# A change to a kernel

A Trainium2 kernel in raw Bass. Each change is traced through the code before it is run; then its result is given, and at the end why.

## The inputs

From the reference program:

~~~python
D_MODEL = 1024
BATCH = 1
SEQ = 256
DEPTH = 2
CHUNK = 64
D_MIX = D_MODEL
CONV_GROUPS = 8
CONV_GROUP_DIM = 64
W_CONV = CONV_GROUPS * CONV_GROUP_DIM
CONV_K = 3
LRU_HEADS = 8
LRU_HEAD_DIM = 64
W_LRU = LRU_HEADS * LRU_HEAD_DIM
LRU_CONV_K = 4
RG_C = 8.0
D_IN_TOT = 3 * W_CONV + 2 * W_LRU
D_FF = 3584
N_EXPERTS = 8
TOP_K = 2
N_DENSE = (DEPTH + 1) // 2
N_MOE = DEPTH // 2
EPS = 1e-6
RMS_EPS = 1e-6
SSD_WIDTH = D_MODEL
SSD_HEAD_DIM = 64
SSD_HEADS = SSD_WIDTH // SSD_HEAD_DIM
SSD_GROUPS = 2
SSD_HEADS_PER_GROUP = SSD_HEADS // SSD_GROUPS
SSD_STATE = 64
SSD_CONV = 4
SSD_CHUNK = 128
SSD_CONV_DIM = SSD_WIDTH + 2 * SSD_GROUPS * SSD_STATE
GLA_HEADS = 8
GLA_VALUE_WIDTH = D_MODEL
GLA_KEY_WIDTH = D_MODEL // 2
GLA_HEAD_K = GLA_KEY_WIDTH // GLA_HEADS
GLA_HEAD_V = GLA_VALUE_WIDTH // GLA_HEADS
GLA_GATE_RANK = 16
GLA_GATE_NORMALIZER = 16.0
GLA_CHUNK = 64
EVEN_IN_WIDTH = sum(EVEN_SPLITS)
EVEN_MIX_WIDTH = SSD_WIDTH + GLA_VALUE_WIDTH
MOBA_HEADS = 16
def setup_inputs(seed=0):
    out = dict(first_inputs(seed))
    for name, value in second_inputs(seed + 1).items():
        if name != "x":
            out[name + "_2"] = value
    return out
def setup_inputs(seed=0):
    import zlib
    import numpy as np
    out = dict(_drawn_inputs(seed))
    spreads = {}
    factors = {'lru_ba': 8.0,
     'lru_bx': 8.0,
     'even_conv_b_2': 4.085,
     'even_ssd_norm_2': 4.984,
     'even_gate_b_2': 3.949,
     'even_gla_norm_2': 7.942,
     'odd_norm_2': 8.0,
     'final_norm_2': 2.727}
    for name, (base, spread) in spreads.items():
        noise = np.random.default_rng([zlib.crc32(name.encode()), seed]).standard_normal(out[name].shape)
        drawn = base * np.exp(spread * noise) if base else spread * noise
        out[name] = jnp.asarray(drawn.astype(out[name].dtype))
    for name, factor in factors.items():
        out[name] = (out[name] * factor).astype(out[name].dtype)
    return out
~~~

## The kernel

This version passes the check below. Parts that the changes do not touch are left out, as marked.

~~~python
from contextlib import ExitStack
import concourse.bass as bass
from concourse import mybir
F32 = mybir.dt.float32
F32R = mybir.dt.float32r
I32 = mybir.dt.int32
BF16 = mybir.dt.bfloat16
ALU = mybir.AluOpType
ACT = mybir.ActivationFunctionType
AX_X = mybir.AxisListType.X
P = 128
D = 1024
S = 256
NT = S // P
KD = D // P
# ... lines 16 to 18 left out
NG = FF // GW
NE = 8
NJ0 = 6
NJMAX = 9
RAW, SPL = 6, 3
# ... lines 24 to 27 left out
U_MOE = U_LRU1 + 14
U_SSD = U_MOE + 12 * NG
# ... lines 30 to 33 left out
C_FNORM, C_FE = 79, 88
R0, R1 = 120, 87
XR = 2
STORED = 4
SLOTS = 6
FEAT = ((0, 1024), (1024, 1024), (2048, 1024), (3072, 512))
STEPS = len(FEAT)
# ... lines 41 to 43 left out
def step_units(steps):
    gate, up, down, at = [], [], [], 0
    for n in range(steps):
# ... lines 47 to 50 left out
        if n:
            m = FEAT[(n - 1) % STEPS][1] // S
            down.append(range(at, at + m))
            at += m
    down.append(range(at, at + FEAT[-1][1] // S))
    assert down[-1].stop == steps // STEPS * JU
    return gate, up, down
# ... lines 58 to 64 stand in the diff
    for j, count, _ in RUNS:
        gate, up, down = UNITS[count]
        for n in range(len(gate) + 1):
            for part, table in (("g", gate), ("u", up), ("d", None)):
# ... lines 69 to 71 left out
                here = (j, n, part)
# ... lines 73 to 78 left out
                    f += 1
    assert f == len(PHASES) and done == STATIC
# ... lines 81 to 87 stand in the diff
            order += [("B", 4 * ahead[a] + i) for i in range(4)]
    assert len(order) == STATIC + 4 * len(PHASES) and all(k == "A" for k, _ in order[-RAW:])
    return order
ORDER = load_order()
# ... lines 92 to 96 left out
def build(nc, a, out):
    with ExitStack() as ctx:
# ... lines 99 to 101 left out
        def sem(name):
            if name not in made:
                made[name] = ctx.enter_context(nc.semaphore(name))
            return made[name]
# ... lines 106 to 108 left out
        X = sb("X", [P, NT, D])
# ... lines 110 to 117 left out
        with nc.sbuf_tensor("gb", [P, 4096], F32) as gb:
# ... lines 119 to 123 left out
        ustr = sb("ustr", [P, P])
        ones = sb("ones", [P, P])
# ... lines 126 to 132 left out
        RB = sb("RB", [P, S])
        LTM = sb("ltm", [P, NE * NE])
# ... lines 135 to 141 stand in the diff
            for s in shape:
                n *= s
            v = A[:, o:o + n]
            return v if len(shape) == 1 else v.rearrange(
                "p (a b) -> p a b" if len(shape) == 2 else "p (a b c) -> p a b c",
                **dict(zip("abc", shape)))
# ... lines 148 to 153 left out
        H = 8224
        HTOK = ar(H, NT, D)
# ... lines 156 to 175 left out
        CH, MX, SMX = ar(832, NT, NE), ar(848, NT), ar(852, NT)
        OV, OVR, SEL = ar(868, NE), ar(876, NE), ar(884, NE)
        T16, T8 = ar(900, NT, NE), ar(920, NE)
# ... lines 179 to 185 stand in the diff
        CNT, CNX, IDX, CAP = ar(4680, NE), ar(4688, NE), ar(4696, NE), ar(4704, NE)
        G6, SELJ, PRD = ar(4712, 6, 6), ar(4748, 6, 6), ar(4784, 6, 6)
        T8X, CBX, NAT = ar(4820, NT, NE), ar(4836, NT, NE), ar(4852, NT, NE)
        T5, C5, V5, H5, F5, S5, W5, RT = (ar(4868 + 12 * i, NT, SLOTS) for i in range(8))
        YACC, HBC = HTOK[:, 0, :], HTOK[:, 1, :]
# ... lines 191 to 199 left out
        def load_wait(k, d):
            if isinstance(d, int) and 0 <= k - U_MOE < len(ORDER):
                kind, i = ORDER[k - U_MOE]
# ... lines 203 to 232 left out
        def _(sp):
            def fetch(k, d, src):
# ... lines 235 to 237 left out
                dst = raw[:, k % RAW, :]
                if len(src.shape) == 3:
                    dst = dst.rearrange("p (k n) -> p k n", k=src.shape[1])
# ... lines 241 to 252 left out
            def rows(o, src, pat):
                src = src.rearrange(pat, p=P)
                par(gb[o:o + src.shape[0], 2176:2304], src)
            def gate_weights():
                sp.wait_ge(sem("bd_zero"), 1)
                for l in range(2):
                    for m, w in enumerate((a["lru_wa"], a["lru_wx"])):
                        for r in range(2):
                            dst = gb[64 * r:64 * r + 64, 1024 * l + 512 * m:1024 * l + 512 * (m + 1)]
# ... lines 262 to 333 left out
                    sp.wait_ge(sem("router_made"), 2)
# ... lines 335 to 345 left out
            sp.wait_ge(sem("router_made"), 4)
# ... lines 347 to 379 left out
        def _(pool):
            steps = [0]
            s_pool = sem("pool_step")
            def link(ins):
                steps[0] += 1
                ins.then_inc(s_pool, 1)
                pool.wait_ge(s_pool, steps[0])
# ... lines 387 to 392 left out
            link(pool.affine_select(out=ustr[:, :], in_=ones[:, :], compare_op=ALU.is_gt, fill=0.0,
                                    base=0, pattern=[[1, P]], channel_multiplier=-1))
# ... lines 395 to 400 left out
            link(pool.affine_select(out=bdm[:, 64:128], in_=bdm[:, 64:128], compare_op=ALU.is_ge, fill=0.0,
                                    base=-64, pattern=[[0, 64]], channel_multiplier=1))
# ... lines 403 to 430 left out
                pool.memset(COMB[:, :, 9:14], 0.0).then_inc(sem("m_ylo"), 2 * STORED + 1)
# ... lines 432 to 434 left out
                pool.wait_ge(sem("r_step"), 4)
# ... lines 436 to 453 left out
                pool.tensor_copy(tab[:, 6:12], IDX[:, 2:8]).then_inc(sem("router_made"), 1)
# ... lines 455 to 459 left out
                pool.tensor_scalar(POS[:, :, 12:14], T8X[:, :, 6:8], -1.0, None, ALU.add).then_inc(sem("router_made"), 1)
            def overflow():
# ... lines 462 to 473 left out
                pool.wait_ge(sem("r_step"), 5)
# ... lines 475 to 490 left out
                pool.tensor_copy(tab[:, 0:6], TF[:, 0:6]).then_inc(sem("router_made"), 1)
            def two_rows():
                def total6(o, x):
# ... lines 494 to 502 stand in the diff
                link(pool.tensor_tensor(V5, V5, S5, ALU.mult))
# ... lines 504 to 507 left out
                link(pool.tensor_tensor(F5, V5, S5, ALU.subtract))
# ... lines 509 to 534 stand in the diff
                if k == 6:
                    pool.wait_ge(sem("s_xs"), 2)
# ... lines 537 to 545 left out
                if k == 3:
# ... lines 547 to 549 left out
                    pool.tensor_tensor(HTOK[:, 0, :], X[:, 0, :], BG, ALU.mult).then_inc(sem("router_made"), 1)
# ... lines 551 to 568 left out
        def _(act):
            steps = [0]
            s_act = sem("act_step")
            def link(ins):
                steps[0] += 1
                ins.then_inc(s_act, 1)
                act.wait_ge(s_act, steps[0])
            def split(u):
                c, d = u
                if c >= U_END and not isinstance(d, int):
                    return
                k = raw_at(u)
                act.wait_ge(w_loaded[k % RAW], plus(16 * (k // RAW + 1), 16, d))
                if c >= SPL or not isinstance(d, int):
                    act.wait_ge(w_used, plus(c - SPL + 1, 6, d))
                for h in range(2):
                    n = slice(h * UW // 2, (h + 1) * UW // 2)
                    act.activation(hi_of(u)[:, n], raw[:, k % RAW, n], ACT.Copy).then_inc(w_hi, 1)
            def after(c, d=0, n=1):
                for i in range(n):
                    split((c + i + SPL, d))
            def rows(o, src, pat):
                src = src.rearrange(pat, p=P)
                act.dma_start(A[o:o + src.shape[0], 0:128], src).then_inc(s_par, 16)
# ... lines 593 to 601 left out
            act.activation(A[:, 7200:8224], X[:, 0, :], ACT.Square, accum_out=ssq[:, 0:1]).then_inc(sem("ssq_a"), 1)
# ... lines 603 to 605 left out
            def load_gain(src):
                act.dma_start(BG, src.partition_broadcast(P)).then_inc(s_bg, 16)
            X0 = (5, 8)
            RAW_NORM = {1: 0, 2: 1, 3: 2, 4: 3, 7: 4}
            def turn_raw(n, gain, base=0):
                for c in range(KD):
                    act.wait_ge(sem("c_turned"), KD * n + (c | 1) + 1)
                    act.activation(hhi[:, S * c:S * (c + 1)], ps[:, base + c // 2, (c % 2) * S:(c % 2 + 1) * S], ACT.Copy,
                                   scale=gain(c)).then_inc(sem("c_hi"), 1)
# ... lines 615 to 633 left out
            def gcol(t, o):
                return lambda c: PT[:, t, o + c:o + c + 1]
# ... lines 636 to 735 left out
                act.wait_ge(sem("r_step" if i else "router_made"), 1)
                act.activation(hhi[:, 1024 * i:1024 * (i + 1)], HTOK[:, i, :], ACT.Copy, scale=rst[:, i:i + 1]).then_inc(sem("htok_hi"), 1)
            load_gain(a["norm_final"])
            act.wait_ge(sem("r_step"), 3)
# ... lines 740 to 745 left out
            def gath_hi(k):
                for h in range(2):
                    act.wait_ge(sem("m_gth"), plus(h + 1, 2, k))
                    act.activation(XEh[:, 1024 * h:1024 * (h + 1)], ps[:, 4 * h:4 * h + 2, :].rearrange("p b n -> p (b n)"),
                                   ACT.Copy).then_inc(sem("m_xhi"), gathers(k, h))
            def silu_e(j, n):
                w = FEAT[n % STEPS][1]
                if n or not isinstance(j, int) or j:
                    act.wait_ge(sem("m_h"), plus(n, STEPS, j))
                act.activation(MSG[:, 0:w], ps[:, 0:w // 512, :].rearrange("p b n -> p (b n)"), ACT.Silu).then_inc(sem("m_silu"), 1)
            def ht_hi(j, n):
                w = FEAT[n % STEPS][1]
                act.wait_ge(sem("m_tr"), plus(n + 1, STEPS, j))
                act.activation(HTh[:, 0:w], ps[:, 4:4 + w // 512, :].rearrange("p b n -> p (b n)"), ACT.Copy).then_inc(sem("m_hthi"), 1)
            def small_gath(half):
                act.wait_ge(sem("h_turned"), NG + half + 1)
# ... lines 762 to 769 stand in the diff
                    act.wait_ge(sem("h_turned"), NG + g + 3)
                    act.activation(HBC[:, 0:w], ps[:, 6:6 + w // 512, :].rearrange("p b n -> p (b n)"), ACT.Copy).then_inc(sem("h_evicted"), 1)
                f = PHASE_AT.get(here, (None,))[0]
                if f is not None and PHASES[f][0] == "g" and LAST_HALF[f]:
                    w = FEAT[PHASES[f][1]][1]
                    act.wait_ge(b_used, 4 * (f + 1))
                    act.activation(HBC[:, 0:w], ps[:, 6:6 + w // 512, :].rearrange("p b n -> p (b n)"), ACT.Silu).then_inc(sem("h_evicted"), 1)
            def y_hi(j, last):
                for h in range(2):
                    if h:
                        used(*last)
                    else:
                        act.wait_ge(sem("y_half"), plus(1, 1, j))
                    act.activation(Yh[:, 512 * h:512 * (h + 1)], ps[:, 2 + h, :], ACT.Copy).then_inc(sem("m_yhi"), 1)
# ... lines 784 to 791 stand in the diff
                for n in range(len(gate)):
                    early = 2 if n == 1 else 0
                    after(u0 + gate[n][0], d, early)
# ... lines 795 to 810 left out
                    if n == STEPS:
                        used(u0 + down[n - 1][-1], d)
                        outs[0]()
                    if n and not loop:
                        small((j, n, "d"))
                if following is not None:
                    gath_hi(following)
                if len(outs) == 1:
                    y_hi(j, (u0 + down[-1][-1], d))
                    after(u0 + down[-1][0], d, 2)
                else:
                    after(u0 + down[-1][0], d)
                    used(u0 + down[-1][-1], d)
                    outs[-1]()
                    after(u0 + down[-1][-1], d)
                if not loop:
# ... lines 827 to 831 left out
            act.wait_ge(sem("router_made"), 4)
# ... lines 833 to 1048 left out
            act.activation(A[:, 7200:8224], X[:, 0, :], ACT.Square, accum_out=ssq[:, 0:1]).then_inc(sem("ssq_a"), 1)
            for h in range(2):
                act.wait_ge(sem("x_ready"), XR + 1 + h)
                act.activation(A[:, 7200 - 1024 * h:7712 - 1024 * h], X[:, 1, 512 * h:512 * (h + 1)], ACT.Square, accum_out=ssq[:, 1 + h:2 + h]).then_inc(sem("ssq_a"), 1)
            for i in range(NT):
                act.wait_ge(sem("rstd"), 10 + i)
                act.wait_ge(sem("x_gain"), i + 1)
                act.activation(HTOK[:, i, 0:512], XO[:, i, 0:512], ACT.Copy, scale=rst[:, i:i + 1]).then_inc(sem("res_a"), 1)
        @block.vector
        def _(dve):
            steps = [0]
            s_dve = sem("dve_step")
            def link(ins):
                steps[0] += 1
                ins.then_inc(s_dve, 1)
                dve.wait_ge(s_dve, steps[0])
            def tt(o, x, y, op):
                return dve.tensor_tensor(o, x, y, op)
            def split(u):
                c, d = u
                if c >= U_END and not isinstance(d, int):
                    return
                k = raw_at(u)
                for h in range(2):
                    n = slice(h * UW // 2, (h + 1) * UW // 2)
                    dve.wait_ge(w_hi, plus(2 * c + h + 1, 12, d))
                    dve.tensor_tensor(lo_of(u)[:, n], raw[:, k % RAW, n], hi_of(u)[:, n].bitcast(F32), ALU.subtract).then_inc(w_lo, 1)
            def after(c, d=0, n=1):
                for i in range(n):
                    split((c + i + SPL, d))
# ... lines 1079 to 1091 left out
            def ssq_of(k, src, junk):
                if k == 0:
                    dve.wait_ge(s_x, 16)
                dve.tensor_tensor_reduce(junk, src, src, 1.0, 0.0, ALU.mult, ALU.add, ssq[:, 1:2]).then_inc(sem("ssq_v"), 1)
            def normed(k, src):
                dve.wait_ge(sem("rstd"), k + 1)
                for i in range(NT):
                    dve.tensor_scalar(HTOK[:, i, :], src[:, i, :], rst[:, i:i + 1], None, ALU.mult).then_inc(sem("h_ready"), 1)
# ... lines 1100 to 1108 left out
            def gcol(t, o):
                return lambda c: PT[:, t, o + c:o + c + 1]
            def residual_halves(n, last, d=0, step=2, bank=4):
                for i in range(NT):
                    for h in range(2):
                        if i + h < 2:
                            dve.wait_ge(sem("proj_half"), 2 * (n - (n > 3)) + i + 1)
                        else:
                            used(last, d)
                        ins = tt(X[:, i, 512 * h:512 * (h + 1)], X[:, i, 512 * h:512 * (h + 1)], ps[:, bank + step * i + h, :], ALU.add)
                        ins.then_inc(sem("x_half"), 1)
            def turn_raw(n, gain, base=0):
                for c in range(KD):
                    dve.wait_ge(sem("c_hi"), KD * (n - (n > 2)) + (c | 1) + 1)
                    dve.scalar_tensor_tensor(hlo[:, S * c:S * (c + 1)], ps[:, base + c // 2, (c % 2) * S:(c % 2 + 1) * S], gain(c),
                                             hhi[:, S * c:S * (c + 1)].bitcast(F32), ALU.mult, ALU.subtract).then_inc(sem("c_lo"), 1)
            def spread(k):
                dve.wait_ge(sem("rb"), k)
                link(dve.tensor_copy(RB[:, :], ps[:, 7, 0:S]))
            def residual(last, d=0, bank=4):
# ... lines 1129 to 1252 left out
                ins.then_inc(sem("h_joined"), 1)
# ... lines 1254 to 1286 left out
            for c in (2, 3, 6, 7):
                dve.wait_ge(sem("c_turned"), KD * 2 + (c | 1) + 1)
# ... lines 1289 to 1292 left out
            tt(HTOK[:, 1, :], X[:, 1, :], BG, ALU.mult).then_inc(sem("r_step"), 1)
            def low_rows(i):
                n = slice(1024 * i, 1024 * (i + 1))
                dve.wait_ge(sem("htok_hi"), i + 1)
                dve.scalar_tensor_tensor(hlo[:, n], HTOK[:, i, :], rst[:, i:i + 1], hhi[:, n].bitcast(F32), ALU.mult, ALU.subtract).then_inc(sem("htok_lo"), 1)
# ... lines 1298 to 1301 left out
            SR = srt[:, 0:512].rearrange("p (i s) -> p i s", i=NT)
            ST = srt[:, 512:768]
            SB = srt[:, 1024:1408].rearrange("p (i s) -> p i s", i=3)
            Yh, Yl = yb[:, 0:1024], yb[:, 1024:2048]
            MSG, MHF = ar(6176, 1024), ar(7200, 1024)
# ... lines 1307 to 1313 stand in the diff
            link(tt(e3(GT3), other, own, ALU.is_gt))
            link(tt(e3(EQ3), other, own, ALU.is_equal))
# ... lines 1316 to 1318 left out
            dve.tensor_scalar(CH, T16, 2.0, None, ALU.is_lt).then_inc(sem("r_step"), 1)
            link(dve.tensor_reduce(MX, L, AX_X, ALU.max))
            tt(EX, L, MX.unsqueeze(2).to_broadcast([P, NT, NE]), ALU.subtract).then_inc(sem("r_step"), 1)
            dve.wait_ge(sem("rstd"), 4)
            low_rows(0)
            dve.wait_ge(sem("r_step"), 2)
# ... lines 1325 to 1331 left out
            dve.tensor_copy(CNT, R[:, 2, :]).then_inc(sem("r_step"), 1)
# ... lines 1333 to 1337 left out
            tt(NAT, EX, MX.unsqueeze(2).to_broadcast([P, NT, NE]), ALU.mult).then_inc(sem("r_step"), 1)
# ... lines 1339 to 1352 left out
            def ht_lo(j, n):
                w = FEAT[n % STEPS][1]
                dve.wait_ge(sem("m_hthi"), plus(n + 1, STEPS, j))
                tt(HTl[:, 0:w], ps[:, 4:4 + w // 512, :].rearrange("p b n -> p (b n)"), HTh[:, 0:w].bitcast(F32),
                   ALU.subtract).then_inc(sem("m_htlo"), 1)
            def hid(j, n):
                w = FEAT[n % STEPS][1]
                dve.wait_ge(sem("m_silu"), plus(n + 1, STEPS, j))
                tt(MHF[:, 0:w], MSG[:, 0:w], ps[:, 4:4 + w // 512, :].rearrange("p b n -> p (b n)"), ALU.mult).then_inc(sem("m_h"), 1)
            def scatter(k):
                dve.wait_ge(sem("m_sct"), k)
                for i in range(NT):
                    for h in range(2):
                        ins = dve.scalar_tensor_tensor(X[:, i, 512 * h:512 * (h + 1)], ps[:, 6 * i + h, :], JC[:, i:i + 1],
                                                       X[:, i, 512 * h:512 * (h + 1)], ALU.mult, ALU.add)
                ins.then_inc(sem("m_sev"), 1)
            def weights_of(j):
                dve.tensor_copy(JC, COMB[:, :, bass.ds(j, 1)].rearrange("p i o -> p (i o)"))
            def y_lo(j):
                for h in range(2):
# ... lines 1373 to 1386 stand in the diff
                    for s in range(2):
                        ins = dve.tensor_scalar(SB[:, i, 64 * s:64 * (s + 1)], iot[:, 0:64], POS[:, i % 2, 12 + s:13 + s], None, ALU.is_equal)
                ins.then_inc(sem("h_joined"), 1)
            def small(here):
# ... lines 1391 to 1393 left out
                kind, g, _ = PHASES[f]
                dve.wait_ge(b_used, 4 * (f + 1))
                if kind == "u":
                    w = FEAT[g][1]
# ... lines 1398 to 1407 stand in the diff
                    early = 2 if n == 1 else 0
                    after(u0 + gate[n][0], d, early)
# ... lines 1410 to 1430 stand in the diff
                    if n == 2 and following is not None:
                        onehot(following, dve.snap(j + 1) if loop else j + count)
                    if n == len(gate) - 1:
                        after(u0 + down[n - 1][0], d, 2)
                        ht_lo(j, n)
                        after(u0 + down[n - 1][2], d, 2)
                    elif n:
                        after(u0 + down[n - 1][0], d, len(down[n - 1]))
                    if n and not loop:
                        small((j, n, "d"))
                if following is not None:
                    gath_lo(following)
                if placed is not None:
                    y_lo(j)
                after(u0 + down[-1][0], d, 2)
                if not loop:
                    small((j, len(gate), "d"))
            gath_lo(G0)
            run(0, U_MOE, 0, 2, G0 + 1)
            run(2, U_MOE + 2 * JU, 0, 2, G0 + 2)
# ... lines 1451 to 1458 stand in the diff
            dn = dve.snap(njobs * NG - 2 * NG)
            for h in range(2):
                dve.wait_ge(sem("m_sct"), plus(h, 1, njobs))
                for i in range(NT):
                    dve.scalar_tensor_tensor(X[:, i, 512 * h:512 * (h + 1)], ps[:, 4 + 2 * i + h, :], JC[:, i:i + 1],
                                             X[:, i, 512 * h:512 * (h + 1)], ALU.mult, ALU.add).then_inc(sem("x_half"), 1)
            turn_raw(3, gcol(1, C_FE))
            dve.wait_ge(sem("x_half"), 16)
            ssq_of(4, X[:, 1, :], HTOK[:, 1, :])
            XP, CVV = ar(0, 10, 259), ar(2592, 10, S)
            link(dve.memset(XP[:, :, 0:3], 0.0))
            dve.wait_ge(sem("rstd"), 5)
            dve.wait_ge(s_bg, 32)
            dve.wait_ge(sem("c_turned"), KD * 4)
# ... lines 1473 to 1556 left out
            def state(n):
# ... lines 1558 to 1560 left out
                for r in range(2):
                    pr = slice(64 * r, 64 * r + 64)
# ... lines 1563 to 1770 left out
        def _(pe):
# ... lines 1772 to 1851 left out
            def turn_raw(n, i, h, base=0):
                pe.wait_ge(sem("x_half"), 4 * n + (2 * h + i if n == 3 else 2 * i + h) + 1)
                for c in range(4 * h, 4 * h + 4):
                    o = (c % 2) * S + P * i
                    ins = pe.transpose(ps[:, base + c // 2, o:o + P], X[:, i, P * c:P * (c + 1)], ident[:, :])
                    if i == 1:
                        ins.then_inc(sem("c_turned"), 1)
# ... lines 1859 to 1925 left out
            def down(u, q, first=False, last=False, o=0):
# ... lines 1927 to 1930 left out
                pe.wait_ge(sem("h_joined"), g + 1)
# ... lines 1932 to 1965 left out
            for k in range(KD):
                pe.wait_ge(sem("r_fv" if k & 2 else "r_fa"), 2 * (k // 4) + k % 2 + 1)
                for i in range(NT):
                    ins = pe.matmul(ps[:, 6 + i, 0:NE], hTf[:, k, P * i:P * (i + 1)], WR[:, k, :], start=k == 0, stop=k == KD - 1)
            ins.then_inc(sem("r_ps"), 1)
# ... lines 1971 to 1978 stand in the diff
            TKh = hhi[:, :].rearrange("p (i n) -> p i n", i=NT)
# ... lines 1980 to 1982 left out
            SR = srt[:, 0:512].rearrange("p (i s) -> p i s", i=NT)
            ST = srt[:, 512:768].rearrange("p (i t) -> p i t", i=NT)
            SB = srt[:, 1024:1408]
# ... lines 1986 to 2000 left out
                    ins.then_inc(sem("m_gth"), gathers(k, h))
            def small_gather(half):
                if half:
                    pe.wait_ge(sem("h_evicted"), NG + 1)
                else:
                    pe.wait_ge(sem("h_joined"), NG + 1)
                for i in range(NT):
                    for c in range(4 * half, 4 * half + 4):
                        o = ps[:, 6 + c % 4 // 2, S * (c % 2):S * (c % 2 + 1)]
                        m = SB[:, P * i:P * i + S]
                        pe.matmul(o, TKh[:, i, P * c:P * (c + 1)], m, start=i == 0 and c % 2 == 0, stop=False)
                        ins = pe.matmul(o, TKl[:, i, P * c:P * (c + 1)], m, start=False, stop=i == 1 and c % 2 == 1)
                ins.then_inc(sem("h_turned"), 1)
# ... lines 2014 to 2020 left out
            def small_in(f, g, h):
                width = FEAT[g][1]
                ks = UW // width
                for i in range(2):
                    got = small_units(f, i)
                    for k in range(ks):
                        kk = ks * (2 * h + i) + k
                        for b in range(width // 512):
                            for s in range(2):
                                pr, o = slice(64 * s, 64 * (s + 1)), width * k + 512 * b
                                ins = pe.matmul(ps[pr, 6 + b, :], XBC[:, kk, pr], got[s][:, o:o + 512], start=kk == 0, stop=kk == KD - 1,
                                                skip_group_check=True)
                    ins.then_inc(b_used, 2)
            def small_down(f, g, h):
                last = FEAT[g][1] // P - 1
                for i in range(2):
                    got = small_units(f, i)
                    for k in range(2):
                        kk = 2 * (2 * h + i) + k
                        for b in range(2):
                            for s in range(2):
                                pr, o = slice(64 * s, 64 * (s + 1)), D * k + 512 * b
                                ins = pe.matmul(ps[pr, 6 + b, :], HBC[:, P * kk + 64 * s:P * kk + 64 * (s + 1)], got[s][:, o:o + 512],
# ... lines 2044 to 2051 stand in the diff
                    for q in range(FEAT[g][1] // P):
                        ins = pe.transpose(ps[:, 6 + q // 4, P * (q % 4):P * (q % 4 + 1)], HBC[:, P * q:P * (q + 1)], ident[:, :])
                    ins.then_inc(sem("h_turned"), 1)
                if here not in PHASE_AT:
                    return
                f = PHASE_AT[here][0]
                kind, g, h = PHASES[f]
                if kind == "g" and h == 0:
                    if g:
                        pe.wait_ge(sem("h_joined"), NG + 2 * g + 1)
# ... lines 2062 to 2107 left out
            def moe_down_halves(units, u0, d):
# ... lines 2109 to 2112 left out
                for h in range(2):
# ... lines 2114 to 2122 left out
                    if h == 0:
                        ins.then_inc(sem("y_half"), 1)
                    else:
                        ins.then_inc(w_used, 1)
            def turn_h(j, n):
                pe.wait_ge(sem("m_h"), plus(n + 1, STEPS, j))
# ... lines 2129 to 2131 left out
            def place(j, s):
                pe.wait_ge(sem("m_silu"), plus(3, STEPS, j))
# ... lines 2134 to 2139 stand in the diff
                for i in range(NT):
                    for h in range(2):
                        n = slice(512 * h, 512 * (h + 1))
# ... lines 2143 to 2145 left out
            def scatter_halves(k):
                for h in range(2):
                    n = slice(512 * h, 512 * (h + 1))
                    pe.wait_ge(sem("m_ylo"), plus(h, 2, k))
# ... lines 2150 to 2154 left out
            def run(j, u0, d, slots, gathered, following=None, placed=None, loop=False):
                gate, up, down = UNITS[len(slots)]
                for n in range(len(gate)):
                    s = slots[n // STEPS]
                    if n or loop or j:
                        pe.wait_ge(sem("m_silu"), plus(n, STEPS, j))
                    if loop and n == 2:
                        pe.wait_ge(sem("m_sev"), j)
                    if placed is not None and n == 3:
                        pe.wait_ge(sem("m_st"), placed)
# ... lines 2165 to 2169 left out
                    if n:
                        pe.wait_ge(sem("m_htlo"), plus(n, STEPS, j))
                    moe_in(up[n], u0, d, n, s, 4)
                    if not loop:
                        small((j, n, "u"))
                    if loop and n == 1:
                        pe.wait_ge(sem("m_silu"), plus(n + 1, STEPS, j))
# ... lines 2177 to 2182 stand in the diff
                        moe_down(down[n - 1], u0, d, n - 1, (j, n) if n == len(gate) - 1 else None)
                    if n and not loop:
                        small((j, n, "d"))
                if following is not None:
                    gather(following, plus(len(gate), STEPS, j))
                else:
                    pe.wait_ge(sem("m_htlo"), plus(len(gate), STEPS, j))
# ... lines 2190 to 2198 left out
            pe.wait_ge(sem("router_made"), 4)
            njobs = pe.value_load(tab[0:1, 4:5], min_val=NJ0, max_val=NJMAX)
            pe.wait_ge(sem("h_joined"), NG + 9)
            with pe.Fori(NJ0 - 1, njobs) as j:
                run(j, U_MOE, pe.snap(j * NG), (0,), j, pe.snap(j + 1), pe.snap(j + 1), loop=True)
            pe.wait_ge(sem("m_st"), njobs)
# ... lines 2205 to 2256 left out
            def cb_t():
                pe.wait_ge(sem("e_xbc"), 3)
                pe.wait_ge(sem("s_xs"), 2)
                for gr in range(2):
                    pr = slice(64 * gr, 64 * gr + 64)
# ... lines 2262 to 2271 left out
            def seg(q):
# ... lines 2273 to 2279 left out
                pe.matmul(ps[:, 4 + q % 2, :], maskb[:, :], identb[:, :].unsqueeze(1).to_broadcast([P, 4, P]), start=True, stop=False,
                          skip_group_check=True)
# ... lines 2282 to 2562 left out
~~~

## The check

Each version is built for the chip and then run in the instruction-level simulator with its race detector on. The run must end, and the outputs must be finite and agree with the reference within bounds. A version can fail by a data race, a semaphore race, a deadlock, NaN or inf, wrong values, a read of memory that it has not written, or a refusal by the build. The simulator fills memory that was never written with NaN and refuses most reads of bytes that still belong to an earlier tile.

## Change 1, to the kernel above

~~~diff
--- before.py
+++ after.py
@@ -58,7 +58,7 @@
 UNITS = {1: step_units(STEPS), 2: step_units(2 * STEPS)}
 PHASES = [(kind, g, h) for g in range(4) for kind in "gud" for h in range(2 if g < 3 else 1)]
 LAST_HALF = [g == 3 or h == 1 for _, g, h in PHASES]
-FIRST_PHASE, PHASE_SPACING = 24, 7.9
+FIRST_PHASE, PHASE_SPACING = 20, 9.0
 STATIC = 5 * JU
 def place_phases():
     at, turn_at, done, f, after_up = {}, {}, 0, 0, None
@@ -81,7 +81,7 @@
     return at, turn_at
 PHASE_AT, TURN_AT = place_phases()
 def load_order():
-    order, ahead = [], {done + SPL - 1: f for f, done in PHASE_AT.values()}
+    order, ahead = [], {done + SPL - 2: f for f, done in PHASE_AT.values()}
     for a in range(STATIC):
         order.append(("A", a))
         if a in ahead:
@@ -135,7 +135,7 @@
         tab = sb("tab", [P, 12], I32)
         srt = sb("srt", [P, 1408], F32R)
         row_of = sb("row_of", [P, 2 * NT], I32)
-        y_rows = nc.dram_tensor("y_rows", ((STORED + 1) * P, D), F32, kind="Internal").ap()
+        y_rows = nc.dram_tensor("y_rows", ((STORED + 1) * P + 1, D), F32, kind="Internal").ap()
         ps = ctx.enter_context(nc.psum_tensor("ps", [P, 8, 512], F32))
         def ar(o, *shape):
             n = 1
@@ -179,7 +179,7 @@
         POS, COMB = ar(2048, NT, 14), ar(2080, NT, 14)
         JP, JC = ar(2108, NT, 2), ar(2112, NT)
         TF = ar(2116, 6)
-        WGT = ar(2128, NT, 2)
+        WS = ar(2124, STORED + 1)
         ROW = ar(1000, NT, 2)
         XBC = ar(1024, KD, P)
         KEY, RNK, MA, JIX, TMA = ar(4640, NE), ar(4648, 6), ar(4656, 6), ar(4664, 6), ar(4672, 6)
@@ -494,9 +494,8 @@
                     link(pool.tensor_tensor(RT[:, :, 0:3], x[:, :, 0:3], x[:, :, 3:6], ALU.add))
                     link(pool.tensor_tensor(RT[:, :, 0:1], RT[:, :, 0:1], RT[:, :, 1:2], ALU.add))
                     link(pool.tensor_tensor(o, RT[:, :, 0:1], RT[:, :, 2:3], ALU.add))
-                for dst, src in ((T5, T8X), (C5, CBX)):
-                    link(pool.tensor_copy(dst[:, :, 0:4], src[:, :, 0:4]))
-                    link(pool.tensor_copy(dst[:, :, 4:6], src[:, :, 6:8]))
+                link(pool.tensor_copy(T5[:, :, 0:4], T8X[:, :, 0:4]))
+                link(pool.tensor_copy(T5[:, :, 4:6], T8X[:, :, 6:8]))
                 link(pool.tensor_scalar(V5[:, :, 0:4], T5[:, :, 0:4], float(P), None, ALU.is_le))
                 link(pool.tensor_scalar(V5[:, :, 4:6], T5[:, :, 4:6], float(P // 2), None, ALU.is_le))
                 link(pool.tensor_scalar(S5, T5, 0.0, None, ALU.is_gt))
@@ -509,26 +508,31 @@
                 for e, first in ((1, P), (2, 2 * P), (3, 3 * P), (4, 4 * P), (5, 4 * P + P // 2)):
                     link(pool.tensor_scalar(T5[:, :, e:e + 1], T5[:, :, e:e + 1], float(first), None, ALU.add))
                 for k, m in enumerate((F5, S5)):
-                    link(pool.tensor_tensor(W5, C5, m, ALU.mult))
-                    total6(WGT[:, :, k:k + 1], W5)
                     link(pool.tensor_tensor(W5, T5, m, ALU.mult))
                     total6(ROW[:, :, k:k + 1], W5)
-                link(pool.tensor_scalar(ROW, ROW, -1.0, 0.0, ALU.add, ALU.max))
+                link(pool.tensor_scalar(RT[:, :, 0:2], ROW, 0.0, float((STORED + 1) * P + 1), ALU.is_equal, ALU.mult))
+                link(pool.tensor_tensor(ROW, ROW, RT[:, :, 0:2], ALU.add))
+                link(pool.tensor_scalar(ROW, ROW, -1.0, None, ALU.add))
                 link(pool.tensor_copy(row_of[:, :], ROW.rearrange("p i k -> p (i k)")))
             def rows_out_and_back():
+                pool.wait_ge(sem("m_ylo"), STORED)
+                pool.dma_start(y_rows[(STORED + 1) * P:(STORED + 1) * P + 1, :].rearrange("o (p i n) -> (o p) i n", p=P, i=NT),
+                               COMB[:, :, 10:14]).then_inc(sem("zero_stored"), 16)
                 for j in range(STORED):
                     pool.wait_ge(sem("m_yhi"), 2 * (j + 1))
                     pool.dma_start(y_rows[P * j:P * (j + 1), :], ar(2592 + 1024 * (j % 2), D)).then_inc(sem(f"y_stored{j % 2}"), 16)
                 pool.wait_ge(sem("h_joined"), NG + 9)
                 pool.dma_start(y_rows[P * STORED:P * (STORED + 1), :], YACC).then_inc(sem("y_stored0"), 16)
+                pool.wait_ge(sem("zero_stored"), 16)
                 for b in range(2):
                     pool.wait_ge(sem(f"y_stored{b}"), 48 - 16 * b)
-                for i in range(NT):
-                    for k in range(2):
+                for k in range(2):
+                    if k:
+                        pool.wait_ge(sem("y_back"), 32)
+                    for i in range(NT):
                         m = 2 * i + k
-                        dst = ar(2592 + 1024 * k, D) if i else HTOK[:, k, :]
-                        pool.indirect_dma_start(dst, None, y_rows[:, :],
-                                                bass.IndirectOffsetOnAxis(ap=row_of[:, m:m + 1], axis=0)).then_inc(sem("y_back"), 16)
+                        pool.indirect_dma_start(X[:, i, :], None, y_rows[:, :], bass.IndirectOffsetOnAxis(ap=row_of[:, m:m + 1], axis=0),
+                                                compute_op=ALU.add).then_inc(sem("y_back"), 16)
             SSQ_A = [1, 2, 3, 6, 7, 8, 9, 10, 11, 12]
             SSQ_V = [1, 2, 3, 3, 4, 5, 6, 6, 7, 7]
             for k in range(10):
@@ -762,8 +766,8 @@
                 act.activation(XBC[:, 4 * half:4 * half + 4, :],
                                ps[:, 6:8, :].rearrange("p b (c s) -> p (b c) s", c=2)[:, :, 0:P], ACT.Copy).then_inc(sem("h_evicted"), 1)
             def small(here):
-                if here in ((0, 1, "u"), (0, 1, "d")):
-                    small_gath(here[2] == "d")
+                if here in ((0, 1, "g"), (0, 1, "u")):
+                    small_gath(here[2] == "u")
                 if here in TURN_AT:
                     g = TURN_AT[here]
                     w = FEAT[g][1]
@@ -784,8 +788,9 @@
             def y_store(j):
                 if j >= 2:
                     act.wait_ge(sem(f"y_stored{j % 2}"), 16 * (j // 2))
+                act.wait_ge(sem("m_st"), STORED // 2 + j // 2 + 1)
                 act.activation(ar(2592 + 1024 * (j % 2), D), ps[:, 2:4, :].rearrange("p b n -> p (b n)"),
-                               ACT.Copy).then_inc(sem("m_yhi"), 2)
+                               ACT.Copy, scale=WS[:, j:j + 1]).then_inc(sem("m_yhi"), 2)
             def run(j, u0, d, outs, following=None, loop=False):
                 gate, up, down = UNITS[len(outs)]
                 last = len(gate) - 1
@@ -1307,7 +1312,7 @@
             dve.wait_ge(s_const, 3)
             dve.wait_ge(sem("r_ps"), 1)
             link(dve.tensor_copy(L, ps[:, 6:8, 0:NE]))
-            dve.memset(JC, 0.0).then_inc(sem("m_st"), STORED)
+            dve.memset(JC, 0.0).then_inc(sem("m_st"), STORED // 2)
             dve.memset(JP, 0.0).then_inc(sem("m_jp"), G0)
             other = L.unsqueeze(2).to_broadcast([P, NT, NE, NE])
             own = L.unsqueeze(3).to_broadcast([P, NT, NE, NE])
@@ -1373,14 +1378,11 @@
                     n = slice(512 * h, 512 * (h + 1))
                     dve.wait_ge(sem("m_yhi"), plus(h + 1, 2, j))
                     tt(Yl[:, n], ps[:, 2 + h, :], Yh[:, n].bitcast(F32), ALU.subtract).then_inc(sem("m_ylo"), 1)
-            def add_rows(i):
-                dve.wait_ge(sem("y_back"), 64)
-                for k in range(2):
-                    rows = ar(2592 + 1024 * k, D) if i else HTOK[:, k, :]
-                    ins = dve.scalar_tensor_tensor(X[:, i, :], rows, WGT[:, i, k:k + 1], X[:, i, :], ALU.mult, ALU.add)
-                    if k == 0:
-                        link(ins)
-                ins.then_inc(sem("r_step"), 1)
+            def slot_weights(j):
+                dve.wait_ge(sem("m_str"), STORED // 2 + j // 2 + 1)
+                if j == 0:
+                    dve.tensor_copy(WS[:, STORED:STORED + 1], ps[:, 0, 2:3])
+                dve.tensor_copy(WS[:, j:j + 2], ps[:, 0, 0:2]).then_inc(sem("m_st"), 1)
             def small_onehot():
                 dve.wait_ge(sem("router_made"), 3)
                 for i in range(3):
@@ -1398,10 +1400,13 @@
                     dve.wait_ge(sem("h_evicted"), NG + 2 * g + 3)
                     tt(HBC[:, 0:w], HBC[:, 0:w], ps[:, 6:6 + w // 512, :].rearrange("p b n -> p (b n)"), ALU.mult).then_inc(sem("h_joined"), 1)
                 elif g == 0:
-                    dve.tensor_copy(YACC, ps[:, 6:8, :].rearrange("p b n -> p (b n)")).then_inc(sem("h_joined"), 1)
+                    dve.wait_ge(sem("m_st"), STORED // 2 + 1)
+                    dve.tensor_scalar(YACC, ps[:, 6:8, :].rearrange("p b n -> p (b n)"), WS[:, STORED:STORED + 1], None,
+                                      ALU.mult).then_inc(sem("h_joined"), 1)
                 else:
                     dve.wait_ge(sem("h_joined"), NG + 2 * g + 1)
-                    tt(YACC, YACC, ps[:, 6:8, :].rearrange("p b n -> p (b n)"), ALU.add).then_inc(sem("h_joined"), 1)
+                    dve.scalar_tensor_tensor(YACC, ps[:, 6:8, :].rearrange("p b n -> p (b n)"), WS[:, STORED:STORED + 1], YACC,
+                                             ALU.mult, ALU.add).then_inc(sem("h_joined"), 1)
             def run(j, u0, d, count, following=None, placed=None, loop=False):
                 gate, up, down = UNITS[count]
                 for n in range(len(gate)):
@@ -1410,21 +1415,22 @@
                     if n:
                         ht_lo(j, n - 1)
                     after(u0 + gate[n][early], d, len(gate[n]) - early)
-                    if n == 1 and not loop and j == 0:
-                        small_onehot()
                     if not loop:
                         small((j, n, "g"))
                     after(u0 + up[n][0], d, len(up[n]))
                     used(u0 + up[n][-1], d)
                     hid(j, n)
+                    if n == 0 and not loop and j == 0:
+                        small_onehot()
                     if not loop:
                         small((j, n, "u"))
                     if n == 1 and loop:
+                        dve.wait_ge(sem("y_back"), 64)
                         scatter(j)
                         dve.wait_ge(sem("m_sev"), j)
                         weights_of(j)
                     if n == 2 and placed is None:
-                        dve.wait_ge(sem("m_gth"), 2 * following)
+                        slot_weights(j)
                     elif n == 2:
                         dve.wait_ge(sem("m_str"), placed)
                         dve.tensor_copy(ST, ps[:, 0, 0:S]).then_inc(sem("m_st"), 1)
@@ -1451,8 +1457,6 @@
             dve.wait_ge(sem("router_made"), 4)
             weights_of(4)
             run(4, U_MOE + 4 * JU, 0, 1, placed=STORED + 1)
-            for i in range(NT):
-                add_rows(i)
             njobs = dve.value_load(tab[0:1, 4:5], min_val=NJ0, max_val=NJMAX)
             with dve.Fori(NJ0 - 1, njobs) as j:
                 run(j, U_MOE, dve.snap(j * NG), 1, dve.snap(j + 1), dve.snap(j + 1), loop=True)
@@ -1971,8 +1975,8 @@
             keep_busy(3, 8)
             pe.wait_ge(sem("r_step"), 2)
             pe.matmul(ps[:, 2, 0:8], ustr[:, :], CH[:, 0, :], start=True, stop=True).then_inc(sem("m_sct"), STORED)
-            pe.matmul(ps[:, 2, 8:16], ones[:, :], CH[:, 0, :], start=True, stop=False).then_inc(sem("y_half"), STORED)
-            pe.matmul(ps[:, 2, 8:16], ustr[:, :], CH[:, 1, :], start=False, stop=True).then_inc(sem("m_str"), STORED)
+            pe.matmul(ps[:, 2, 8:16], ones[:, :], CH[:, 0, :], start=True, stop=False)
+            pe.matmul(ps[:, 2, 8:16], ustr[:, :], CH[:, 1, :], start=False, stop=True).then_inc(sem("m_str"), STORED // 2)
             pe.matmul(ps[:, 2, 16:24], ones[:, :], CH[:, 0, :], start=True, stop=False)
             pe.matmul(ps[:, 2, 16:24], ones[:, :], CH[:, 1, :], start=False, stop=True).then_inc(sem("r_ps"), 1)
             keep_busy(3, 6)
@@ -2044,8 +2048,8 @@
                                                 start=kk == 0, stop=kk == last, skip_group_check=True)
                     ins.then_inc(b_used, 2)
             def small(here):
-                if here in ((0, 1, "u"), (0, 1, "d")):
-                    small_gather(here[2] == "d")
+                if here in ((0, 1, "g"), (0, 1, "u")):
+                    small_gather(here[2] == "u")
                 if here in TURN_AT:
                     g = TURN_AT[here]
                     pe.wait_ge(sem("h_joined"), NG + 2 * g + 2)
@@ -2134,6 +2138,20 @@
                 for i in range(NT):
                     ins = pe.transpose(ps[:, 0, P * i:P * (i + 1)], SR[:, i, P * s:P * (s + 1)].bitcast(F32), ident[:, :])
                 ins.then_inc(sem("m_str"), 1)
+            def slot_weights(j):
+                pe.wait_ge(sem("m_silu"), j * STEPS + 3)
+                pe.wait_ge(sem("router_made"), 4)
+                for s in range(2):
+                    for i in range(NT):
+                        ins = pe.matmul(ps[:, 0, s:s + 1], SR[:, i, P * s:P * (s + 1)].bitcast(F32), COMB[:, i, j + s:j + s + 1],
+                                        start=s == 0 and i == 0, stop=i == 1, skip_group_check=True)
+                if j == 0:
+                    for s in range(2):
+                        pr = slice(64 * s, 64 * (s + 1))
+                        for i in range(NT):
+                            ins = pe.matmul(ps[pr, 0, 2:3], SB[:, P * i + 64 * s:P * i + 64 * (s + 1)].bitcast(F32), CBX[:, i, 6 + s:7 + s],
+                                            start=False, stop=i == 1, skip_group_check=True)
+                ins.then_inc(sem("m_str"), 1)
             def scatter(k, placed, step=6, bank=0):
                 pe.wait_ge(sem("m_ylo"), plus(1, 2, k))
                 pe.wait_ge(sem("m_st"), placed)
@@ -2177,6 +2195,8 @@
                         scatter(j, j)
                     if n == 2 and placed is not None:
                         place(j, s)
+                    elif n == 2:
+                        slot_weights(j)
                     if not loop and n % STEPS == 1 and j + n // STEPS:
                         pe.wait_ge(sem("m_yhi"), 2 * (j + n // STEPS))
                     if n:
~~~

### Trace

1. The hunks, in order.
 - Phase timing: `FIRST_PHASE, PHASE_SPACING` become 20 and 9.0; B loads sit at `done + SPL - 2`.
 - `y_rows` gains one row, number 640.
 - `WGT` goes; `WS = ar(2124, 5)` arrives.
 - Pool `two_rows`: only T5 is packed, and a zero ROW is mapped to another row. `rows_out_and_back`: a zero row is stored on `zero_stored`, and the gathers accumulate into X.
 - ACT: small gather one step earlier; `y_store` waits on `m_st` and scales by WS.
 - DVE: `m_st` seed falls from 4 to 2; `add_rows` goes, `slot_weights` arrives; YACC is scaled by `WS[:, 4:5]`; `small_onehot` moves to n == 0; the loop waits on `y_back` 64; the wait on `m_gth` goes.
 - PE: the `y_half` seed of `STORED` goes; the `m_str` seed falls from 4 to 2; small gather moves earlier; `slot_weights` uses bank 0, columns 0 to 2.

2. WS space. `TF = ar(2116, 6)` covers 2116 to 2121, and WS covers 2124 to 2128. The former WGT started at 2128 and ended at 2131. XBC, POS, COMB and JC (2112, 2113) do not meet these columns. No overlap shows in the printed layout.

3. Row indices. Real rows are 1-based in ROW, so row r gives r - 1, at most 639. A zero ROW gets `0 == 0 -> 1 * 641`, then -1, which is 640. The tensor has 641 rows, so this index is in bounds. The row is filled from `COMB[:, :, 10:14]`, 2 * 4 values on 128 partitions, or 1024. They are zeroed by `pool.memset(COMB[:, :, 9:14], 0.0).then_inc(sem("m_ylo"), 2 * STORED + 1)`, whose increment of 9 satisfies `wait_ge(m_ylo, 4)`. The gathers wait for `zero_stored` 16, so the row has landed.

4. Accumulating gathers. Could the second add to X[:, i] overlap the first? The k = 1 pair waits for `y_back` 32, which is the full count of both k = 0 DMAs. The Trainium skill (DMA: Bandwidth & Descriptors) requires exactly such a wait, and places accumulation on the GpSimd queue; `pool.indirect_dma_start` is there. The destination is X, with no repeated element. The next DVE writer of X, `scatter(j)` in the loop, follows `dve.wait_ge(sem("y_back"), 64)`. That closes this pair.

5. `m_str` counts. Seed 2, `slot_weights(0)` makes 3, `slot_weights(2)` makes 4, and `place` in run 4 makes 5. DVE waits for 2 + 0 + 1 = 3, then 2 + 1 + 1 = 4, then `placed = STORED + 1 = 5`. The loop's first trip then needs 6, given by its own `place`. All agree.

6. `m_st` counts. Seed 2, then 3 for j = 0, 4 for j = 2, 5 for run 4. `y_store(0)` and `y_store(1)` wait for 3; `y_store(2)` and `y_store(3)` wait for 4. The YACC write in phase g == 0 needs 3. The values fit.

7. Bank 0 in `slot_weights`. Its PE waits are `m_silu` at j * 5 - j = 4j, plus 3: step 2's gate has been read by ACT. Can the gate of step 3 overwrite bank 0 before DVE reads it? The wait `if placed is not None and n == 3` does not run here. The DVE stream copies WS before `after(u0 + down[1][0], d, 4)`, whose second unit makes the split of gate[3][0] with SPL = 3. PE needs that low half before step 3; its `w_lo` wait is in left-out lines. Assuming it stands where the splits require it, the FIFO DVE queue puts the copy earlier.

8. The accumulate bits of those matmuls. Only s == 0, i == 0 has `start`, clearing bank 0's bits. Columns 1 and 2 are first written with clear bits, so they overwrite, and i = 1 adds. Column 2 uses partition halves, each a pair of full 32-partition quadrants, so neither half disturbs the other.

9. Operands. COMB for the slots is guarded by `router_made` 4. SB is written by `small_onehot` at (0, 0), and PE's earlier small gather at (0, 1, "g") waits for `h_joined` NG + 1, so it has been written before `slot_weights(0)`. SR is rewritten by `onehot(following)` after DVE has waited for `m_str`, so PE has finished reading it. Removing the `m_gth` wait is covered by that same in-order PE increment.

10. `y_half` counts. The removed increment was `.then_inc(sem("y_half"), STORED)`, a jump of 4. The printed increment left is `ins.then_inc(sem("y_half"), 1)` at h == 0 of `moe_down_halves`. The printed waiter is in `y_hi`: `act.wait_ge(sem("y_half"), plus(1, 1, j))`, which for job j means 1 + j (as `plus(base, step, d)` is used throughout). Did the change lower this target? No hunk touches `y_hi`, and `run(4, ...)` still has one slot, so ACT calls `y_hi(4, ...)` and waits for 5.

11. Following the count: before the change, 4 + 1 from job 4 = 5, exact. The seed stood for the four stored jobs, which use `y_store` and `used(...)` instead. After it, the two runs of stored jobs add nothing through the printed path, and job 4 adds 1. Even if each of runs 0 and 2 called `moe_down_halves` once, the count would be 3, below 5. The call sites are in left-out lines, but they are unchanged and were matched to a seed of 4.

12. Could later work raise it? ACT is stuck before `m_yhi` for job 4. DVE's `y_lo(4)` waits for `m_yhi` and stops. PE goes on into the loop but needs `m_silu` from ACT for job 5, so its next `y_half` increment cannot come. Even that would give only 2. Nothing releases ACT.

13. The removed `r_step` increments of `add_rows`: printed waits reach 5, and the remaining increments are HTOK, CH, EX, CNT and NAT, five in all. No printed wait needs 6.

14. Ranking. The missing four counts on `y_half` stop every schedule at job 4; the bank 0 ordering in step 7 is at most a possible concern. The forecast is a deadlock with ACT waiting for `y_half` 5 while about 1 has been counted.

Verdict before the run: it deadlocks (chance of passing: 8 in 100).

### Result

The version deadlocked.

~~~text
DeadlockException: Deadlock detected!
simulate(): machine quiescent with 25 timeline(s) still parked — deadlock:
  core 0 I-13889: parked on SemWait { wait: SyncWait { sync_type: semaphore, id: 107, ant_name: Some("w_lo"), wait_mode: sem_ge_reg, wait_value: None, wait_reg: Some("PE_tmp_13886") }, receive_overhead_ns: 29 }
  core 0 I-1583: parked on SemWait { wait: SyncWait { sync_type: semaphore, id: 107, ant_name: Some("w_lo"), wait_mode: sem_ge_imm, wait_value: Some(564), wait_reg: None }, receive_overhead_ns: 0 }
  core 0 I-2715: parked on SemWait { wait: SyncWait { sync_type: semaphore, id: 124, ant_name: Some("ssq_a"), wait_mode: sem_ge_imm, wait_value: Some(7), wait_reg: None }, receive_overhead_ns: 8 }
  core 0 I-4126: parked on SemWait { wait: SyncWait { sync_type: semaphore, id: 176, ant_name: Some("y_half"), wait_mode: sem_ge_imm, wait_value: Some(5), wait_reg: None }, receive_overhead_ns: 8 }
[cut]
~~~

## Trying a fix

Steps 10 to 12 found this: the parked wait on `y_half` for 5 is ACT's in `y_hi(4, ...)`, which lost the seed of `STORED`. The waits on `w_lo` and `ssq_a` are other lines'; the list is cut. Restoring the seed mends later jobs too.

~~~diff
--- before.py
+++ after.py
@@ -1976,5 +1976,5 @@
             pe.wait_ge(sem("r_step"), 2)
             pe.matmul(ps[:, 2, 0:8], ustr[:, :], CH[:, 0, :], start=True, stop=True).then_inc(sem("m_sct"), STORED)
-            pe.matmul(ps[:, 2, 8:16], ones[:, :], CH[:, 0, :], start=True, stop=False)
+            pe.matmul(ps[:, 2, 8:16], ones[:, :], CH[:, 0, :], start=True, stop=False).then_inc(sem("y_half"), STORED)
             pe.matmul(ps[:, 2, 8:16], ustr[:, :], CH[:, 1, :], start=False, stop=True).then_inc(sem("m_str"), STORED // 2)
             pe.matmul(ps[:, 2, 16:24], ones[:, :], CH[:, 0, :], start=True, stop=False)
~~~

The seed of 4 plus job 4's increment gives the 5 that ACT needs, and each loop job adds one for its target of `1 + j`. The seed sits on PE ahead of every other increment, as before the change. The risk is a fault hidden so far: the accumulating gathers into X, the WS values or the zero row's index. The trace's counts and bounds for these look consistent, so a pass is more likely than not. Chance of passing: 77 in 100.

The patched version passed the check.

The run confirms that restoring the seed ends the deadlock and that the rest of change 1 passes, though the patched version was not run on a chip. The patch cures the fault and gives up only the removal of that increment; it adds no wait. The forecast's "each loop job adds one" is a guess at left-out call sites of `moe_down_halves`. Lowering the target in `y_hi` by `STORED` would match the same counts; that was not tried.

## Why change 1 failed

A wait for at least a count can end only if the increments that remain can reach its target. The rule comes from the code and the run; the Trainium skill's page on debugging hangs names unsatisfiable semaphore waits as a cause, so a chip would hang too (not run). Before the change, the increment of `STORED` on the `ones` matmul stood in for the four stored jobs, whose outputs go through `y_store`.

The trace in hindsight. The forecast was right, by the true cause. Steps 10 and 11 decided it, and both hold.

Step 1 says "small gather one step earlier", but the diff moves it by one part within step 1, from "u" to "g" and from "d" to "u". Step 7 writes the term `j * STEPS` as "j * 5 - j"; `FEAT` has four entries, so it is 4 * j, the value that the step then uses.

Step 12 says PE "needs `m_silu`" for job 5. That wait binds from the second step of the loop's job, but the message shows a register wait on `w_lo`, likely met first. Step 7 leaned on unprinted `w_lo` waits, and step 11 on unprinted call sites. The failing run settles that `y_half` stayed below its target. The patched version passed with `slot_weights` kept, so the race detector found nothing in the bank 0 order that step 14 left as a possible concern, nor in the gathers into X of step 4.

To carry over. When a change removes or shrinks a seeding increment, list every wait on that semaphore and recount, for each job that waits, whether the increments that remain reach its target. Here the `m_str` and `m_st` waits used the new seed of 2, while the `y_half` wait still counted on 4.
